# A change to a kernel

A Trainium2 kernel in raw Bass. Each change is traced through the code before it is run; then its result is given, and at the end why.

## The inputs

From the reference program:

~~~python
D_MODEL = 1024
BATCH = 1
SEQ = 256
DEPTH = 2
N_MIXERS = 2
N_LAYERS_A = (DEPTH + 1) // 2
N_LAYERS_B = DEPTH // 2
A_HEADS = 4
A_QK_DIM = D_MODEL // (2 * A_HEADS)
A_V_DIM = D_MODEL // A_HEADS
A_CHUNK = 128
A_HQ = A_HEADS * A_QK_DIM
A_HV = A_HEADS * A_V_DIM
A_IN_COLS = 2 * A_HQ + 2 * A_HV + 2 * A_HEADS
B_HEADS = 8
B_HEAD_DIM = D_MODEL // (2 * B_HEADS)
B_V_DIM = 2 * B_HEAD_DIM
B_ROT_DIM = B_HEAD_DIM // 4
ROPE_THETA = 500000.0
Q_BLOCK = 128
B_IN_COLS = 3 * D_MODEL
N_EXPERTS = 16
N_GROUPS = 4
EXPERTS_PER_GROUP = N_EXPERTS // N_GROUPS
TOP_K = 2
D_EXPERT = 512
MOE_BLOCK = 128
EPS = 1e-6
RW_HEADS = 8
RW_HEAD = 64
RW_DIM = RW_HEADS * RW_HEAD
RW_LORA_W = 64
RW_LORA_A = 64
RW_LORA_G = 128
RW_SPLITS = [RW_DIM, 2 * RW_DIM, 3 * RW_DIM, 3 * RW_DIM + RW_LORA_W,
             3 * RW_DIM + RW_LORA_W + RW_LORA_A]
SG_GROUPS = 4
SG_CHUNK = 128
SG_GROUP_DIM = 128
SG_DIM = SG_GROUPS * SG_GROUP_DIM
AB_IN_DIM = AB_SHIFT_DIM + 2 * SG_DIM
MLA_HEADS = 16
def setup_inputs(seed=0):
    out = dict(first_inputs(seed))
    for name, value in second_inputs(seed + 1).items():
        if name != "x":
            out[name + "_2"] = value
    return out
def setup_inputs(seed=0):
    import zlib
    import numpy as np
    out = dict(_drawn_inputs(seed))
    spreads = {}
    factors = {'a_h_norm': 3.146,
     'b_q_norm': 5.425,
     'b_k_norm': 7.773,
     'b_lam_k1': 2.699,
     'b_lam_k2': 3.351,
     'b_o_norm': 3.678,
     'rw_w2_2': 8.0,
     'rw_a0_2': 2.877,
     'rw_k_k_2': 8.0,
     'rw_k_a_2': 4.887,
     'rw_gn_g_2': 8.0,
     'rw_gn_b_2': 7.707,
     'sg_ln_g_2': 8.0,
     'sg_ln_b_2': 8.0,
     'sg_b_2': 2.749,
     'mla_q_norm_2': 8.0,
     'mla_kv_norm_2': 8.0,
     'moe_b_group_2': 8.0,
     'moe_b_expert_2': 8.0}
    for name, (base, spread) in spreads.items():
        noise = np.random.default_rng([zlib.crc32(name.encode()), seed]).standard_normal(out[name].shape)
        drawn = base * np.exp(spread * noise) if base else spread * noise
        out[name] = jnp.asarray(drawn.astype(out[name].dtype))
    for name, factor in factors.items():
        out[name] = (out[name] * factor).astype(out[name].dtype)
    return out
~~~

## The kernel

This version passes the check below. Parts that the changes do not touch are left out, as marked.

~~~python
from contextlib import ExitStack, contextmanager
import math
import numpy as np
import concourse.bass as bass
from concourse import mybir
F32 = mybir.dt.float32
I32 = mybir.dt.int32
ALU = mybir.AluOpType
ACT = mybir.ActivationFunctionType
AX_X = mybir.AxisListType.X
P = 128
D = 1024
KT = D // P
S = 256
TT = S // P
RING = 6
# ... lines 17 to 28 left out
EPS_COL, LN_EPS_COL, GN_EPS_COL, ONE_COL, WARM_COL = 26, 27, 28, 29, 30
CAP = 64
NARROW = 32
FIXED = 2
# ... lines 33 to 76 left out
    names, at, parts = {}, 0, []
# ... lines 78 to 139 left out
class Chip:
    def __init__(self, nc, t, ctx, cnames):
        self.nc, self.t = nc, t
        def sb(name, shape, dt=F32):
            return ctx.enter_context(nc.sbuf_tensor(name, shape, dt))
        self.ring = sb("ring", [P, RING, SLOT])
        self.X = sb("X", [P, KT, S])
        self.H = sb("H", [P, KT, S])
        self.big = sb("scratch", [P, NBUF * BUF])
        self.B = [self.big[:, i * BUF:(i + 1) * BUF] for i in range(NBUF)]
        self.PS = ctx.enter_context(nc.psum_tensor("PS", [P, 8, BANK], F32))
        self.vec = sb("vec", [P, NVEC])
        self.mod = sb("mod", [P, 96])
        self.small = sb("small", [P, 64])
        self.route = sb("route", [P, 136 + S])
        self.later_in = ctx.enter_context(nc.semaphore("later_in"))
        self.later = 0
        self.left = sb("left", [1, 64], I32)
        self.act_rows = sb("act_rows", [P, 512])
        self.ada_win = sb("ada_windows", [P, KT, 63])
        self.ada_ones = sb("ada_ones", [P, 63])
        self.ident = sb("ident", [P, P])
        self.ones = sb("ones", [P, P])
        self.ones64 = sb("ones64", [P, P])
        self.consts = t["consts"]
        self.cnames = cnames
        self.slot_loaded = [ctx.enter_context(nc.semaphore(f"slot_loaded{i}")) for i in range(RING)]
        self.slot_free = [ctx.enter_context(nc.semaphore(f"slot_free{i}")) for i in range(RING)]
        self.plan = []
        self.used = 0
# ... lines 170 to 175 stand in the diff
        at, _ = VCOL[name]
        return self.vec[:, at + j:at + j + w]
    def const(self, name):
        at, w = self.cnames[name]
        return self.consts[:, at:at + w]
    def row(self, name, j=0, w=None):
        at, ww = RCOL[name]
        w = ww if w is None else w
        return self.t["rows"][0:1, at + j:at + j + w].to_broadcast([P, w])
    def unit(self, u):
        _, a, b = self.plan[u].shape
        return self.ring[:, u % RING, 0:a * b].rearrange("p (a b) -> p a b", b=b)
    def loaded(self, eng, u):
        eng.wait_ge(self.slot_loaded[u % RING], 16 * (u // RING + 1))
    def freed(self, u):
        return self.slot_free[u % RING]
    def load(self, sp, v):
        if v >= len(self.plan) or v in self.dynamic:
            return
        if v >= RING:
            sp.wait_ge(self.slot_free[v % RING], v // RING)
        sp.dma_start(self.unit(v), self.plan[v]).then_inc(self.slot_loaded[v % RING], 16)
    def spare(self, i):
        x, at = self.spare_plan[self.spare_used][i]
# ... lines 200 to 205 left out
    def catch_up(self, sp, most=RING):
        for v in self.pending[:most]:
            self.load(sp, v)
        self.pending = self.pending[most:]
    def refill(self, sp, u0, n):
        for u in range(u0, u0 + n):
            self.load(sp, u + RING)
def w_units(w, widths=None):
    k, n = w.shape
    v = w.rearrange("(k p) n -> p k n", p=P)
    out, at = [], 0
    widths = widths or [min(SLOT // (k // P), n)] * (n // min(SLOT // (k // P), n))
    for b in widths:
        out.append(v[:, :, at:at + b])
        at += b
# ... lines 221 to 227 stand in the diff
    for i, (u, _, _, _) in enumerate(tiles):
        if u is not None:
            last_of[u] = i
    with stage(nc, tag, "chain summed evicted late_evicted aside reply landed") as (
            block, chain, summed, evicted, late_evicted, aside, reply, landed):
        @block.sync
        def _(sp):
# ... lines 235 to 241 stand in the diff
            if i in late:
                eng.wait_ge(late_evicted, sum(j in late for j in range(i + 1)))
            else:
                eng.wait_ge(evicted, sum(j not in late for j in range(i + 1)))
        @block.tensor
        def _(pe):
            seen = -1
            for i, (u, pairs, M, N) in enumerate(tiles):
# ... lines 250 to 264 left out
                last.then_inc(summed, 1)
            if tensor_end:
                tensor_end(pe, aside, reply)
        def evictions(eng):
            link = linker(eng, chain)
            for i, (u, _, M, N) in enumerate(tiles):
# ... lines 271 to 279 left out
                evict(eng, i, C.PS[0:M, i % nb, 0:N]).then_inc(evicted, 1)
# ... lines 281 to 290 left out
        if late or vector:
            @block.vector
            def _(dve):
# ... lines 294 to 296 left out
                for i in sorted(late):
                    dve.wait_ge(summed, i + 1)
                    late_evict(link, i, C.PS[0:tiles[i][2], i % nb, 0:tiles[i][3]]).then_inc(late_evicted, 1)
# ... lines 300 to 302 left out
def cm_tiles(C, u, x, cols=None, m=P, kt=KT, at=0):
    w = C.unit(C.used + u)
    cols = cols or w.shape[2] - at
    return [(u, [(w[:, k, at + j * m:at + (j + 1) * m], x[:, k, :]) for k in range(kt)], m, S)
            for j in range(cols // m)]
def tm_tiles(C, u, x, kt=KT, cols=slice(None)):
    w = C.unit(C.used + u)
# ... lines 310 to 316 stand in the diff
    x = src if center is None else v(center)
    gb = min(2, groups)
    banks = groups // gb
    by_root = floor is not None
    step = 2
    steps = per * gb // step
    with stage(nc, tag, "chain made mean_sum centered squared square_sum logged root scaled landed normed logits") as (
# ... lines 324 to 326 left out
        if loads or ahead or C.pending:
            @block.sync
            def _(sp):
                for dst, s in loads:
                    sp.dma_start(dst, s).then_inc(landed, 16)
# ... lines 332 to 334 left out
                if loads:
                    sp.wait_ge(landed, 16 * len(loads))
        @block.vector
        def _(dve):
            link = linker(dve, chain)
            if before is not None:
                for j in range(groups * per):
                    before(j).then_inc(made, 1)
                dve.wait_ge(made, groups * per)
# ... lines 344 to 369 left out
        def _(act):
            for b in range(banks):
                for i in range(steps):
# ... lines 373 to 375 left out
                    elif before is not None:
                        act.wait_ge(made, j + step)
                    nc.scalar.activation(sq[:, j:j + step, :], x[:, j:j + step, :], ACT.Square).then_inc(squared, 1)
            if by_root:
                warm(C, ACT.Sqrt)
            for b in range(banks):
                o, total = out[:, b * gb:b * gb + gb, :], sums[:, b * gb:b * gb + gb, :]
                act.wait_ge(square_sum, b + 1)
                bias = {} if eps is None else dict(bias=C.small[:, eps:eps + 1])
                nc.scalar.activation(o, total, ACT.Sqrt if by_root else ACT.Ln, scale=1.0 / n, **bias).then_inc(
                    root if by_root else logged, 1)
            if not by_root:
                for b in range(banks):
                    o = out[:, b * gb:b * gb + gb, :]
                    act.wait_ge(logged, b + 1)
                    nc.scalar.activation(o, o, ACT.Exp, scale=-0.5).then_inc(root, 1)
            if affine is not None:
                dst, _, bias = affine
# ... lines 394 to 399 stand in the diff
                act.wait_ge(logits, 1)
                nc.scalar.copy(router.sums(C), C.PS[:, LOGIT_BANK, 0:S])
        @block.tensor
        def _(pe):
            if center is not None:
                for b in range(banks):
                    for g in range(b * gb, b * gb + gb):
                        for j in range(per):
                            if before is not None:
                                pe.wait_ge(made, g * per + j + 1)
# ... lines 410 to 412 left out
            for b in range(banks):
                for g in range(b * gb, b * gb + gb):
                    for j in range(per):
                        tile = g * per + j
                        if tile % step == 0:
                            pe.wait_ge(squared, tile // step + 1)
# ... lines 419 to 424 stand in the diff
                w = P // router.groups
                for k in range(KT):
                    g = k % router.groups
                    pe.wait_ge(normed, k + 1)
                    last = nc.tensor.matmul(C.PS[w * g:w * g + w, LOGIT_BANK, 0:S], router.weights(C, k, w), affine[0][:, k, :],
                                            start=(k == g), stop=(k + router.groups >= KT))
                last.then_inc(logits, 1)
LOGIT_BANK = 6
class Router:
    def __init__(self, outputs, groups, scores=None):
        self.outputs, self.groups, self.scores = outputs, groups, scores
    def weights(self, C, k, w):
        return C.B[8][:, k * self.outputs:k * self.outputs + w]
    def bias(self, C):
# ... lines 439 to 443 left out
def modulated_norm(C, tag, gain, shift, scale, loads=(), before=None, ahead=(), router=None):
# ... lines 445 to 447 left out
    def setup(link):
# ... lines 449 to 452 left out
def layer_norm(C, tag, src, g, b, loads=(), before=None, ahead=(), router=None):
# ... lines 454 to 456 left out
def ada_unit(C, pe, at, u, last_u=23):
# ... lines 458 to 469 left out
        last = C.nc.vector.tensor_scalar(acc, w[:, k, :], c, None, ALU.mult) if k == 0 else \
# ... lines 471 to 476 left out
        last = C.nc.tensor.matmul(C.PS[:, bank, at + j:at + j + 1], fold[:, j * P:(j + 1) * P], C.ones[:, 0:1],
                                  start=True, stop=True)
# ... lines 479 to 483 left out
def begin(C):
    nc, t = C.nc, C.t
    rows = C.B[8][:, 512:1024]
    gain, shift, scale = C.v("norm1", 0, 8), C.mod[:, 0:8], C.mod[:, 8:16]
# ... lines 488 to 568 left out
def add_residual(C, gate):
    def evict(dve, i, ps):
        return C.nc.vector.scalar_tensor_tensor(C.X[:, i, :], ps, gate[:, i:i + 1], C.X[:, i, :], ALU.mult, ALU.add)
    return evict
def add_alpha(C, dst):
    def evict(dve, i, ps):
        return C.nc.vector.scalar_tensor_tensor(dst[:, i, :], C.X[:, i, :], ALPHA, ps, ALU.mult, ALU.add)
    return evict
FILL_BANKS = (6, 7)
class Filler:
    def __init__(self, C, tiles, slots):
        self.C, self.tiles, self.slots = C, tiles, slots
        self.at = self.slot = self.seen = 0
    def place(self, t):
        return self.C.PS[:, FILL_BANKS[t % 2], 0:S]
    def fill(self, pe, made, taken):
        self.slot += 1
        upto = KT * len(self.tiles) * self.slot // self.slots
        while self.at < upto:
            t, k = divmod(self.at, KT)
            u, pairs, _ = self.tiles[t]
            if k == 0:
                if t == 0 or u != self.tiles[t - 1][0]:
                    self.C.loaded(pe, u)
                if t >= 2:
                    pe.wait_ge(taken, t - 1)
            last = self.C.nc.tensor.matmul(self.place(t), *pairs[k], start=(k == 0), stop=(k == KT - 1))
            if k == KT - 1:
                last.then_inc(made, 1)
            self.at += 1
    def made_in(self, slot):
        return len(self.tiles) * slot // self.slots
    def take(self, dve, made, taken, upto):
        while self.seen < upto:
            t = self.seen
            dve.wait_ge(made, t + 1)
            u, _, dst = self.tiles[t]
            if t + 1 == len(self.tiles) or self.tiles[t + 1][0] != u:
                dve.sem_inc(self.C.freed(u), 1)
            self.C.nc.vector.tensor_copy(dst, self.place(t)).then_inc(taken, 1)
            self.seen += 1
def attention(C, tag, items, scale, causal, maps, scores, values, combine, buf, mask, fill=()):
# ... lines 611 to 614 left out
    E = [buf[:, i * W:(i + 1) * W].rearrange("p (m k) -> p m k", m=maps) for i in range(4)]
    at = 4 * W
# ... lines 617 to 622 left out
    ahead = len(first)
    bank = lambda i, w0, w1: C.PS[:, first[i % ahead]:first[i % ahead] + maps, w0:w1]
    filler = Filler(C, fill, 3 * n)
    units = sorted({u for u, _, _ in fill})
    with stage(nc, tag, "chain scored limit expd probs transposed probs_T pv_done out fill_made fill_taken") as (
# ... lines 628 to 711 left out
        def _(act):
            for i in range(n + 4):
# ... lines 714 to 720 left out
                if i >= 4:
# ... lines 722 to 724 left out
                    _, M, _ = values(h, 0)[0]
# ... lines 726 to 728 left out
                if i < n:
                    act.wait_ge(limit, i + 1)
                    if i >= 4:
                        act.wait_ge(transposed, i - 3)
                    for m in range(maps):
                        last = nc.scalar.activation(E[i % 4][:, m, 0:nks[i] * P], C.PS[:, first[i % ahead] + m, 0:nks[i] * P],
                                                    ACT.Exp, bias=mx[i % 4][:, m:m + 1], scale=scale,
# ... lines 736 to 741 stand in the diff
    t, misc = C.t, C.B[4]
    gates = t["a_w_in"].rearrange("(k p) n -> p k n", p=P)[:, :, 3072:3080]
    return [(misc[:, 32 * g:32 * g + 32].rearrange("p (k n) -> p k n", n=4), gates[:, :, 4 * g:4 * g + 4]) for g in range(2)] + [
            (misc[:, 64:64 + 512], C.const("sel")), (misc[:, 576:704], C.const("key_le"))]
# ... lines 746 to 748 left out
def mlstm(C):
    nc = C.nc
    Q, K_ = tiles3(C.B[0], 0, 4), tiles3(C.B[0], 4, 4)
    V = C.B[1].rearrange("p (t v) -> p t v", t=TT)
    O = tiles3(C.B[2])
    NUM = tiles3(C.B[3])
# ... lines 755 to 761 left out
    at = [i for i, x in enumerate(ML_UNITS) if x == "w"]
    tiles = cm_tiles(C, at[0], C.H) + cm_tiles(C, at[1], C.H) + tm_tiles(C, at[2], C.H) + tm_tiles(C, at[3], C.H) \
        + cm_tiles(C, at[4], C.H) + cm_tiles(C, at[5], C.H) \
        + [(None, [(misc[:, 4 * k:4 * k + 36], C.H[:, k, :]) for k in range(KT)], 36, S)]
    def evict(act, i, ps):
# ... lines 767 to 780 left out
        for n, at in enumerate(fold_at):
# ... lines 782 to 848 left out
    with stage(nc, "ml_mix", names) as (block, chain, bcast, scored, lowered, expd, weighted, summed, abs_den, divided, gated,
# ... lines 850 to 881 left out
        def _(act):
# ... lines 883 to 905 left out
            for b in range(2):
                act.wait_ge(square_sum, 2 * b + 2)
                nc.scalar.activation(R4[:, 2 * b:2 * b + 2, :], C.PS[:, 2 * b:2 * b + 2, 0:S], ACT.Ln,
                                     bias=C.small[:, EPS_COL:EPS_COL + 1], scale=1.0 / 256).then_inc(logged, 1)
# ... lines 910 to 947 left out
    tiles = cm_tiles(C, 0, NUM) + cm_tiles(C, 1, NUM)
# ... lines 949 to 953 left out
def diff_attention(C):
    nc = C.nc
    Q, K_ = tiles3(C.B[0]), tiles3(C.B[1])
    V = C.B[2].rearrange("p (t v) -> p t v", t=TT)
    O = tiles3(C.B[3])
# ... lines 959 to 964 left out
    at = [i for i, x in enumerate(DA_UNITS) if x == "w"]
    tiles = sum([cm_tiles(C, u, C.H) for u in at[0:4]], []) + tm_tiles(C, at[4], C.H) + tm_tiles(C, at[5], C.H)
# ... lines 967 to 973 left out
        a, tt = divmod(i - 16, 2)
# ... lines 975 to 1005 left out
    for n, (X, gain) in enumerate(((Q, C.v("b_q_norm")), (K_, C.v("b_k_norm")))):
# ... lines 1007 to 1010 left out
    with ExitStack() as held:
        squared, square_sum, logged, root, normed, scaled, turned, roped, folded, added_up = (
            held.enter_context(nc.semaphore(f"da_{n}")) for n in (
# ... lines 1014 to 1055 left out
        def vector_part(dve, link, evicted, aside, reply, landed):
# ... lines 1057 to 1062 left out
            for cs in (range(4), range(4, 8)):
# ... lines 1064 to 1066 left out
                for c in cs:
                    x, gain, _, r = chunks[c]
# ... lines 1069 to 1084 left out
    def post(link, b):
# ... lines 1086 to 1088 left out
    at = [i for i, x in enumerate(DA_OUT_UNITS) if x == "w"]
# ... lines 1090 to 1105 left out
    project(C, "da_out", cm_tiles(C, at[0], O) + cm_tiles(C, at[1], O), len(DA_OUT_UNITS), add_residual(C, C.mod[:, 64:72]),
            on="dve", loads=moe1_loads(C), vector_at={0: fold_one(0), 1: fold_one(1), 3: fold_one(2), 5: fold_one(3), 8: biased},
# ... lines 1108 to 1112 left out
def mla(C):
# ... lines 1114 to 1116 left out
    V = C.B[4].rearrange("p (t v) -> p t v", t=TT)
    CQ, CKV = tiles3(C.B[5], 0, 2), tiles3(C.B[5], 2, 2)
    kpe = C.B[5][:, 4 * S:5 * S]
    R = tiles3(C.B[5], 5, 2)
    O = tiles3(C.B[6])
# ... lines 1122 to 1124 left out
    WQ = C.big[:, 6 * BUF:8 * BUF].rearrange("p (k h c) -> p k h c", k=2, c=P)
    WK = C.B[8][:, 0:1024].rearrange("p (k c) -> p k c", c=P)
    T = C.B[8][:, 1024:2048].rearrange("p (n h t) -> p n h t", n=2, h=2)
    SQ = C.H[:, :, :].rearrange("p j t -> p (j t)")[:, 0:1024]
    u0 = C.used
    tiles = cm_tiles(C, 0, C.X) + [(None, [(WK[:, k, :], C.X[:, k, :]) for k in range(KT)], P, S)]
# ... lines 1131 to 1145 left out
    def evict(act, i, ps):
# ... lines 1147 to 1150 left out
    def post(link, b):
# ... lines 1152 to 1154 left out
    both = tiles3(C.B[5], 0, 4)
    norm(C, "mla_n", both, 2, 2, C.ones[:, :], 256, EPS_COL, SQ, R, post)
    wkv = C.unit(C.used + 1)
    tiles = [(None, [(WQ[:, k, h, :], CQ[:, k, :]) for k in range(2)], P, S) for h in range(16)]
# ... lines 1159 to 1162 left out
    def evict(act, i, ps):
# ... lines 1164 to 1170 left out
        g, tt = divmod(i - 24, 2)
        return nc.scalar.copy(V[:, tt, g * 512:(g + 1) * 512], ps)
    r, turned = slice(64, 96), slice(96, 128)
    def ropes(dve, link, evicted, aside, reply, landed):
# ... lines 1175 to 1181 left out
        for j in range(8):
            dve.wait_ge(evicted, 2 * j + 2)
# ... lines 1184 to 1186 left out
    XK, XV = tiles3(C.B[8]), C.B[5].rearrange("p (t v) -> p t v", t=TT)
    u0 = C.used
    fill = [(u0 + j // 4, [(C.unit(u0 + j // 4)[:, k, j % 4 * P:(j % 4 + 1) * P], C.H[:, k, :]) for k in range(KT)], XK[:, j, :])
            for j in range(KT)]
    fill += [(u0 + 2, [(C.H[:, k, tt * P:(tt + 1) * P], C.unit(u0 + 2)[:, k, a * S:(a + 1) * S]) for k in range(KT)],
              XV[:, tt, a * S:(a + 1) * S]) for tt in range(TT) for a in range(2)]
    attention(C, "mla_att", [(h, qb) for h in range(16) for qb in range(TT)], 96 ** -0.5, True, 1,
              lambda h, mm, qb, nk: [(QS[h // 8][0:96, h % 8, qb * P:(qb + 1) * P], KS[h // 8][0:96, h % 8, 0:nk * P])],
              lambda h, kb: [(V[:, kb, h * 64:(h + 1) * 64], 64, 0)],
              (lambda h, qb: O[64 * (h % 2):64 * (h % 2) + 64, h // 2:h // 2 + 1, qb * P:(qb + 1) * P], None),
              C.B[7], mask, fill)
# ... lines 1198 to 1223 stand in the diff
        mean_sum, centered, squared, square_sum, logged, root, scaled, normed = (
            held.enter_context(nc.semaphore(f"{tag}_ln_{n}")) for n in (
                "mean_sum", "centered", "squared", "square_sum", "logged", "root", "scaled", "normed"))
        def pe_means(pe, aside, reply):
            for j in range(KT):
                last = nc.tensor.matmul(means, C.ones[:, :], src[:, j, :], start=(j == 0), stop=(j == KT - 1))
            last.then_inc(mean_sum, 1)
        def pe_squares(pe, aside, reply):
            for j in range(KT):
                if j % 2 == 0:
                    pe.wait_ge(squared, j // 2 + 1)
                last = nc.tensor.matmul(squares, C.ones[:, :], sq[:, j, :], start=(j == 0), stop=(j == KT - 1))
            last.then_inc(square_sum, 1)
        def dve_norm(dve, link, evicted, aside, reply, landed):
            dve.wait_ge(mean_sum, 1)
            for j in range(0, KT, 2):
                nc.vector.scalar_tensor_tensor(cen[:, j:j + 2, :], means.unsqueeze(1).to_broadcast([P, 2, S]), -1.0 / D,
                                               src[:, j:j + 2, :], ALU.mult, ALU.add).then_inc(centered, 1)
            dve.wait_ge(centered, KT // 2)
            dve.wait_ge(root, 1)
# ... lines 1244 to 1246 left out
        def act_squares(act, aside, evicted):
            for j in range(0, KT, 2):
                act.wait_ge(centered, j // 2 + 1)
                nc.scalar.activation(sq[:, j:j + 2, :], cen[:, j:j + 2, :], ACT.Square).then_inc(squared, 1)
        def act_root(act, aside, evicted):
            act.wait_ge(square_sum, 1)
            nc.scalar.activation(r, squares, ACT.Ln, bias=C.small[:, LN_EPS_COL:LN_EPS_COL + 1], scale=1.0 / D).then_inc(logged, 1)
            act.wait_ge(logged, 1)
            nc.scalar.activation(r, r, ACT.Exp, scale=-0.5).then_inc(root, 1)
        def act_bias(act, aside, evicted):
            for j in range(KT):
                act.wait_ge(scaled, j + 1)
                nc.scalar.activation(C.X[:, j, :], C.X[:, j, :], ACT.Identity, bias=bias[:, j:j + 1]).then_inc(normed, 1)
        def pe_wait(pe, aside, reply):
            pe.wait_ge(normed, KT)
        if made:
# ... lines 1263 to 1275 stand in the diff
        self.E, self.cap = E, CAP
        self.wide = 4 if E == 16 else 3
        self.first_wide = E == 16
        self.htok = C.B[6].rearrange("p (t d) -> p t d", t=TT)
        self.yacc = tiles3(C.B[7])
        b = C.big[:, 8 * BUF:10 * BUF]
        self.xg = b[:, 0:1024].rearrange("p (k c) -> p k c", k=KT)
        self.yg = b[:, 1024:2048]
        self.gT = b[:, 2048:2048 + S]
        self.gT_next = b[:, 3840:3840 + S]
        self.pick = b[:, 2304:2560].rearrange("p (t c) -> p t c", t=TT)
        self.sil = b[:, 2560:3072]
        self.actT = b[:, 3072:3584].rearrange("p (f c) -> p f c", f=4)
        self.actT_narrow = b[:, 3072:3328].rearrange("p (f c) -> p f c", f=4)
        self.pick_w = b[:, 3584:3840].rearrange("p (t c) -> p t c", t=TT)
        self.act = C.act_rows[:, :]
        w = E + 2
        self.rank = C.route[:, 0:2 * w].rearrange("p (t e) -> p t e", t=TT)
        self.gate = C.route[:, 2 * w:4 * w].rearrange("p (t e) -> p t e", t=TT)
        self.iota = C.route[:, 136:136 + S]
        self.left = C.left[0:1, 0:32]
        self.order = C.left[0:1, 32:32 + E - FIXED]
        self.list_row = C.H[:, :, :].rearrange("p k t -> p (k t)")[0:1, :]
        self.count = self.list_row[:, 544:544 + E]
        self.slots = self.list_row[:, 760:760 + E]
        self.ow_gu = C.big[:, 0:8192]
        self.ow_down = C.big[:, 8192:12288].rearrange("p (k n) -> p k n", k=4)
class Leftover:
    def __init__(self, C, M):
        h = C.H[:, :, :].rearrange("p k t -> p (k t)")
        self.htok = M.htok
        self.pick = h[:, 0:128].rearrange("p (t c) -> p t c", t=TT)
        self.pick_w = h[:, 128:384].rearrange("p (t c) -> p t c", t=TT)
        self.gT_next = h[:, 384:640]
        self.xg = h[:, 640:1152].rearrange("p (k c) -> p k c", k=KT)
# ... lines 1311 to 1331 left out
def route(C, tag, M, X, hier, ahead, sources):
    nc = C.nc
    E, G = M.E, 4
    per = E // G
    router = ROUTER2 if hier else ROUTER1
# ... lines 1337 to 1341 left out
    def take(n, w=None):
        at = o[0]
        o[0] += TT * n
        return b[:, at:at + TT * n].rearrange("p (t n) -> p t n", t=TT)
# ... lines 1346 to 1354 left out
    n, u0 = E - FIXED, C.used
# ... lines 1356 to 1359 left out
    with stage(nc, tag, "chain logits sig chosen ranks ex tokens picked weighed gathered ranked placed ordered") as (
# ... lines 1361 to 1372 left out
        def _(pe):
# ... lines 1374 to 1398 left out
            for k in range(KT):
# ... lines 1400 to 1403 left out
                for tt in range(TT):
                    dst = C.PS[:, k // 4, (k % 4) * P:(k % 4 + 1) * P] if M.first_wide else C.PS[:, 0, 64 * k:64 * k + 64]
# ... lines 1406 to 1530 left out
    live, before, key, one, first = (o1(i) for i in range(5))
# ... lines 1532 to 1553 left out
    for tt in range(TT):
# ... lines 1555 to 1566 left out
def gather(C, M, w, done, rows=None):
# ... lines 1568 to 1570 left out
        for tt in range(TT):
            nc.tensor.matmul(C.PS[:, k // 4, (k % 4) * P:(k % 4) * P + w], M.htok[:, tt, k * P:(k + 1) * P],
                             M.pick[:, tt, 0:w], start=(tt == 0), stop=(tt == 1))
    for tt in range(TT):
        last = nc.tensor.transpose(C.PS[0:rows, 3, tt * P:(tt + 1) * P], M.pick_w[:, tt, 0:rows], C.ident[:, :])
    last.then_inc(done, 1)
def take_gathered(C, M, w, done, rows=None):
# ... lines 1578 to 1582 left out
def row_product(C, x, ws, bank, col=slice(None), ks=None):
# ... lines 1584 to 1594 left out
        for tt in range(TT):
            nc.tensor.matmul(C.PS[:, 0, 64 * k:64 * k + 64], M.htok[:, tt, k * P:(k + 1) * P], M.pick[:, tt, 0:64],
                             start=(tt == 0), stop=(tt == 1))
    for tt in range(TT):
        last = nc.tensor.transpose(C.PS[:, 1, tt * P:(tt + 1) * P], M.pick_w[:, tt, :], C.ident[:, :])
# ... lines 1600 to 1646 left out
        last = nc.tensor.transpose(C.PS[:, bank, f * P:f * P + w], M.act[0:w, f * P:(f + 1) * P], C.ident[0:w, 0:w])
# ... lines 1648 to 1652 left out
        last = nc.tensor.matmul(C.PS[:, bank, j * S:(j + 1) * S], M.yg[0:w, d * P:(d + 1) * P], gT[0:w, :],
                                start=True, stop=True)
# ... lines 1655 to 1661 left out
    E, u0, WIDE = M.E, C.used, M.wide
# ... lines 1663 to 1971 left out
def moe1(C, tag, l):
    t = C.t
    M = Moe(C, 16)
    gu, dn = moe1_rows(t, l)
    src = (lambda e: gu[e, :, 0:4, :], lambda e: gu[e, :, 4:8, :], lambda e: dn[e])
    route(C, tag + "r", M, C.H, False, (2,), src)
    both = M.ow_gu.rearrange("p (k n) -> p k n", k=KT)
# ... lines 1979 to 1981 left out
    def close(k):
# ... lines 1983 to 1985 left out
def moe2(C, tag, l):
    t = C.t
    M = Moe(C, 32)
    g, u, d = moe2_rows(t, l)
    src = (lambda e: g[e], lambda e: u[e], lambda e: d[e])
# ... lines 1991 to 1994 left out
    T = M.yacc
    def close(k):
# ... lines 1997 to 2008 left out
def mixer_ab(C, close):
    nc = C.nc
    B = C.B
# ... lines 2012 to 2015 left out
    MIX = tiles3(B[9])
# ... lines 2017 to 2025 left out
    tiles = cm_tiles(C, 0, C.X) + tm_tiles(C, 1, C.X) + cm_tiles(C, 2, C.X)
# ... lines 2027 to 2032 left out
    def evict(act, i, ps):
# ... lines 2034 to 2062 left out
        both = lambda x: x.unsqueeze(1).to_broadcast([P, TT, 512])
# ... lines 2064 to 2077 left out
        g, tt = divmod(i - first_mix, 2)
# ... lines 2079 to 2081 left out
    def shifts(dve, link, evicted):
        for n in range(3):
            dve.wait_ge(evicted, 12 + 4 * n)
            shift(dve, link, 4 * n, 4, DF[1 + n])
    project(C, "ab_in", tiles, 6, evict, loads=mixer_ab_loads(C), late=late, late_evict=mixed, vector=gate_norm,
            vector_end=shifts, scalar_at={9: gate_root, first_mix + 8: low_rank}, tensor_at={0: whole})
    w2, g2 = B[9][:, 0:512], B[9][:, 512:1024]
    r, k, v = PR[:, 0:4, :], PR[:, 4:8, :], PR[:, 8:12, :]
    A, G = half(B[3], 0), half(B[3], 1)
    LW, CS = half(B[4], 0), half(B[4], 1)
    KK, BV = half(B[5], 0), half(B[5], 1)
    K2, E = half(B[6], 0), half(B[6], 1)
    At, Bt, Kt, Rt = half(B[7], 0), half(B[7], 1), half(B[8], 0), half(B[8], 1)
    RN = half(B[8], 1)
# ... lines 2096 to 2098 left out
    Bs, Ks = BV, K2
    by_chunk = lambda x: x.rearrange("p j (c u) -> p j c u", u=RC)
    to_end = PC.unsqueeze(3).to_broadcast([P, 4, S // RC, RC])
    Btok, Ktok = (B[4][:, i * 1024:(i + 1) * 1024].rearrange("p (t c) -> p t c", t=TT) for i in range(2))
# ... lines 2103 to 2120 stand in the diff
                        last = nc.tensor.transpose(C.PS[:, turned_at[n] + tt, j * P:(j + 1) * P],
                                                   src[:, j, tt * P:(tt + 1) * P], C.ident[:, :])
                last.then_inc(turned, 1)
            low_rank(0, w2[0:64, :], PR[0:64, 12, :])
            for j in range(4):
                if j % 2 == 0:
                    pe.wait_ge(squared, j // 2 + 1)
                last = nc.tensor.matmul(bank_sums[:, j, :], C.ones64[:, :], SQ[:, j, :], start=True, stop=True)
            last.then_inc(square_sum, 1)
# ... lines 2130 to 2143 stand in the diff
                act.wait_ge(scaled_k, 2 * i + 2)
                nc.scalar.activation(SQ[:, 2 * i:2 * i + 2, :], KK[:, 2 * i:2 * i + 2, :], ACT.Square).then_inc(squared, 1)
# ... lines 2146 to 2152 stand in the diff
            act.wait_ge(logged, 1)
            nc.scalar.activation(RN, RN, ACT.Exp, scale=-0.5).then_inc(root, 1)
# ... lines 2155 to 2168 stand in the diff
            for j in range(4):
                nc.vector.tensor_scalar(KK[:, j, :], k[:, j, :], C.v("rw_k_k_2", j), None, ALU.mult).then_inc(scaled_k, 1)
            link(nc.vector.memset(E, 1.0))
            link(nc.vector.memset(flat(E).rearrange("p (n c) -> p n c", c=RC)[:, :, 0:1], 0.0))
            dve.wait_ge(evicted, 4)
            link(nc.vector.tensor_scalar(LW, LW, -math.exp(-0.5), None, ALU.mult))
            link(nc.vector.tensor_tensor_scan(flat(CS), flat(E), flat(LW), 0.0, ALU.mult, ALU.add))
            dve.wait_ge(square_sum, 1)
            nc.vector.tensor_scalar(RN, bank_sums, 1e-24, None, ALU.max).then_inc(floored, 1)
            link(nc.vector.tensor_tensor(LW, CS, LW, ALU.subtract))
            dve.wait_ge(evicted, 8)
# ... lines 2180 to 2185 left out
            last.then_inc(bonus_in, 1)
            dve.wait_ge(root, 1)
            link(nc.vector.tensor_tensor(KK, KK, RN, ALU.mult))
            dve.sem_inc(unit_k, 1)
            link(nc.vector.tensor_tensor(BV, KK, A, ALU.mult))
            dve.wait_ge(expd, 1)
            link(nc.vector.tensor_tensor(Kt, K2, Bt, ALU.mult))
            link(nc.vector.tensor_tensor(Bt, BV, Bt, ALU.mult))
            dve.wait_ge(expd, 2)
            link(nc.vector.tensor_copy(PC, by_chunk(Rt)[:, :, :, RC - 1]))
            nc.vector.tensor_tensor(by_chunk(Bs), by_chunk(Bt), to_end, ALU.mult).then_inc(made, 1)
            nc.vector.tensor_tensor(by_chunk(Ks), by_chunk(Kt), to_end, ALU.mult).then_inc(made, 1)
# ... lines 2198 to 2222 left out
    with stage(nc, "rw_tri", names) as (block, chain, product, ut, um, ot, w_begun, nt, mb, mk, squared, taken, applied, grown,
# ... lines 2224 to 2307 left out
        def _(dve):
            mark, need = marker(dve, chain)
            for tb in range(TT):
# ... lines 2311 to 2335 left out
                for g in range(2):
# ... lines 2337 to 2339 left out
                    ys, ps = Y[:, hs[g], :], bank(bk(tb, 4) + g)
# ... lines 2341 to 2373 left out
    unit = Hf[:, 0:64]
    YT, YI = half(B[8], 0), half(B[1], 1)
# ... lines 2376 to 2482 left out
    def setup(link):
# ... lines 2484 to 2486 left out
    def post(link, b):
        w = slice(2 * b, 2 * b + 2)
        for j in range(2 * b, 2 * b + 2):
            last = nc.vector.scalar_tensor_tensor(YI[:, j, :], YI[:, j, :], C.v("rw_gn_g_2", j), RN[:, j, :], ALU.mult, ALU.mult)
# ... lines 2491 to 2501 stand in the diff
        units = [w for e in range(0, n, 2) for x in parts for w in (x[e], x[e + 1])]
        spare.append(list(zip(units[3:6], buffers)))
        dynamic.update(range(len(plan) + 3, len(plan) + len(units) - 3))
        return units[0:3] + units[6:]
# ... lines 2506 to 2509 left out
    for l in range(2):
        if l == 0:
            plan += mixed(ML_UNITS, iter(w_units(t["a_w_in"][:, 0:3072]))) + w_units(t["a_w_out"])
        else:
            plan += mixed(DA_UNITS, iter(w_units(t["b_w_in"]))) + mixed(DA_OUT_UNITS, iter(w_units(t["b_w_out"])))
        gu, dn = moe1_rows(t, l)
        plan += experts_of((gu[:, :, 0:4, :], gu[:, :, 4:8, :], dn), 16, (1, 2, 0))
# ... lines 2517 to 2529 stand in the diff
    with ExitStack() as ctx:
        C = Chip(nc, t, ctx, cnames)
        C.plan, C.spare_plan, C.dynamic = weight_plan(t)
        begin(C)
        close = None
        for l in range(2):
            mod = C.mod[:, 48 * l:48 * l + 48]
            if l:
                modulated_norm(C, f"n1_{l}", C.v("norm1", 8 * l, 8), mod[:, 0:8], mod[:, 8:16], (), close)
            (mlstm, diff_attention)[l](C)
            modulated_norm(C, f"n2_{l}", C.v("norm2", 8 * l, 8), mod[:, 24:32], mod[:, 32:40], ahead=(0, 1), router=ROUTER1)
# ... lines 2541 to 2548 stand in the diff
        assert C.used == len(C.plan)
        with stage(nc, "end", "stored") as (block, stored):
            @block.sync
# ... lines 2552 to 2606 left out
~~~

## The check

Each version is built for the chip and then run in the instruction-level simulator with its race detector on. The run must end, and the outputs must be finite and agree with the reference within bounds. A version can fail by a data race, a semaphore race, a deadlock, NaN or inf, wrong values, a read of memory that it has not written, or a refusal by the build. The simulator fills memory that was never written with NaN and refuses most reads of bytes that still belong to an earlier tile. The race detector takes semaphore waits and drains, with what follows from them, as order. Queue order serves between TensorE's matmuls and transposes, except in the row-tile case below; on another engine it does not order a compute instruction's write after an earlier compute instruction's read, whatever the distance. It also counts as data races, when nothing orders them, two engines on one PSUM bank and 32-partition quadrant, reads included; two matmuls from different row tiles of one tiling mode into one bank and quadrant; and two Pool instructions in which different Q7 cores both read or both write the same 16 partitions, the cores being counted from each operand's start partition. A wait on an engine's compute instruction covers its earlier compute instructions. Most reads of SBUF or PSUM bytes last written under another tensor's name are refused, padding included.

## Change 1, to the kernel above

~~~diff
--- before.py
+++ after.py
@@ -170,6 +170,7 @@
         self.spare_loaded = [ctx.enter_context(nc.semaphore(f"spare_loaded{i}")) for i in range(3)]
         self.spare_plan = []
         self.dynamic = set()
+        self.values_made = ctx.enter_context(nc.semaphore("values_made"))
         self.pending = []
         self.spare_used = 0
     def v(self, name, j=0, w=1):
@@ -221,7 +222,7 @@
     assert at == n
     return out
 def project(C, tag, tiles, units, evict, on="act", nb=4, loads=(), late={}, late_evict=None,
-            vector=None, vector_end=None, scalar_at={}, tensor_at={}, tensor_end=None, vector_at={}):
+            vector=None, vector_end=None, scalar_at={}, tensor_at={}, tensor_end=None, vector_at={}, refills=None):
     nc = C.nc
     u0 = C.used
     last_of = {}
@@ -235,7 +236,11 @@
             for dst, src in loads:
                 sp.dma_start(dst, src).then_inc(landed, 16)
             C.catch_up(sp)
-            C.refill(sp, u0, units)
+            if refills is None:
+                C.refill(sp, u0, units)
+            else:
+                for v in range(u0 + RING, u0 + RING + refills):
+                    C.load(sp, v)
             if loads:
                 sp.wait_ge(landed, 16 * len(loads))
         def gone(eng, i):
@@ -310,7 +315,7 @@
     return [(u, [(x[:, k, tt * P:(tt + 1) * P], w[:, k, cols]) for k in range(kt)], P, w[:, 0, cols].free_size())
             for tt in range(TT)]
 def norm(C, tag, src, groups, per, mat, n, eps, sq, out, post=None, affine=None, center=None, floor=None,
-         setup=None, loads=(), before=None, ahead=(), router=None):
+         setup=None, loads=(), before=None, ahead=(), router=None, fill=None):
     nc = C.nc
     v = lambda x: x if len(x.shape) == 3 else x.rearrange("p (j t) -> p j t", t=S)
     src, sq = v(src), v(sq)
@@ -394,6 +399,8 @@
                 for k in range(per):
                     act.wait_ge(scaled, k + 1)
                     nc.scalar.activation(dst[:, k, :], dst[:, k, :], ACT.Identity, bias=bias[:, k:k + 1]).then_inc(normed, 1)
+            if fill is not None:
+                fill[1](act)
             if router is not None:
                 if router.scores:
                     table(C, router.scores)
@@ -419,6 +426,8 @@
                         last = nc.tensor.matmul(sums[:, g, :], mat, sq[:, tile, :],
                                                 start=(j == 0), stop=(j == per - 1))
                 last.then_inc(square_sum, 1)
+            if fill is not None:
+                fill[0](pe)
             if router is not None:
                 if loads:
                     pe.wait_ge(landed, 16 * len(loads))
@@ -736,6 +745,34 @@
                                                     accum_out=sm[i % 4][:, m:m + 1])
                     last.then_inc(expd, 1)
     C.used += len(units)
+class MemoryValues:
+    BANKS = (2, 3)
+    def __init__(self, C, units, mem):
+        self.C, self.units, self.mem = C, units, mem
+        self.at = 0
+    def keep(self):
+        return self.C.ring[:, self.mem % RING, KT * S:].rearrange("p (t v) -> p t v", t=TT)
+    def fill(self, pe, n):
+        C, M = self.C, self.C.unit(self.mem)
+        for self.at in range(self.at, self.at + n):
+            t, k = divmod(self.at, KT)
+            a, tt = divmod(t, TT)
+            if self.at == 0:
+                C.loaded(pe, self.mem)
+            if k == 0 and tt == 0:
+                C.loaded(pe, self.units[a])
+            last = C.nc.tensor.matmul(C.PS[:, self.BANKS[tt], :], M[:, k, tt * P:(tt + 1) * P], C.unit(self.units[a])[:, k, :],
+                                      start=(k == 0), stop=(k == KT - 1))
+            if k == KT - 1:
+                last.then_inc(C.values_made, 1)
+        self.at += 1
+    def take(self, act, t):
+        C = self.C
+        a, tt = divmod(t, TT)
+        act.wait_ge(C.values_made, t + 1)
+        C.nc.scalar.copy(self.keep()[:, tt, a * 512:(a + 1) * 512], C.PS[:, self.BANKS[tt], :])
+        if tt == TT - 1:
+            act.sem_inc(C.freed(self.units[a]), 1)
 def tiles3(x, j0=0, n=KT):
     return x[:, j0 * S:(j0 + n) * S].rearrange("p (j t) -> p j t", t=S)
 def mlstm_loads(C):
@@ -1198,26 +1235,26 @@
     T = tiles3(C.B[0])
     project(C, "mla_out", cm_tiles(C, 0, O) + cm_tiles(C, 1, O), 2, add_alpha(C, T), on="dve")
     return T
-def cross_attention_loads(C):
-    return [(tiles3(C.B[5]), C.t["mem_T"])]
-def cross_attention(C, tag, src, gain, bias, made=False):
+def cross_attention(C, tag, src, gain, bias, begun=None):
     nc = C.nc
     Q, O = tiles3(C.B[1]), tiles3(C.B[4])
-    M, K_, V = (C.H[:, :, :], tiles3(C.B[8]), C.B[5]) if made else (tiles3(C.B[5]), tiles3(C.B[2]), C.B[3])
-    V = V.rearrange("p (t v) -> p t v", t=TT)
-    units = 3 if made else 6
-    tiles = [] if made else cm_tiles(C, 0, M) + cm_tiles(C, 1, M) + tm_tiles(C, 2, M)
-    keys = 0 if made else 8
-    tiles += tm_tiles(C, units - 3, M)
+    made = begun is None
+    if made:
+        M, K_, V = C.H[:, :, :], tiles3(C.B[8]), C.B[5].rearrange("p (t v) -> p t v", t=TT)
+        units, n_values = 3, 2
+        tiles = tm_tiles(C, 0, M)
+    else:
+        M, K_, V = C.unit(begun.mem), tiles3(C.B[2]), begun.keep()
+        units, n_values = 7, 1
+        tiles = tm_tiles(C, 1, M)[1:] + cm_tiles(C, 2, M) + cm_tiles(C, 4, M)
     first_q = len(tiles)
     tiles += cm_tiles(C, units - 2, C.X) + cm_tiles(C, units - 1, C.X)
     def evict(act, i, ps):
-        if i < keys:
-            return nc.scalar.copy(K_[:, i, :], ps)
+        if i < n_values:
+            return nc.scalar.copy(V[:, TT - n_values + i, 512:1024], ps)
         if i >= first_q:
             return nc.scalar.copy(Q[:, i - first_q, :], ps)
-        a, tt = divmod(i - first_q + 4, 2)
-        return nc.scalar.copy(V[:, tt, a * 512:(a + 1) * 512], ps)
+        return nc.scalar.copy(K_[:, i - n_values, :], ps)
     cen, sq, r = tiles3(C.B[6]), tiles3(C.B[7]), C.B[9][:, 0:S]
     means, squares = C.PS[:, 4, 0:S], C.PS[:, 5, 0:S]
     with ExitStack() as held:
@@ -1263,13 +1300,17 @@
             at = dict(tensor_at={0: pe_means, 1: pe_squares, first_q: pe_wait}, scalar_at={0: act_squares, 1: act_root, 2: act_bias})
         else:
             at = dict(tensor_at={1: pe_means, 3: pe_squares, first_q: pe_wait}, scalar_at={1: act_squares, 3: act_root, 5: act_bias})
-        project(C, tag + "in", tiles, units, evict, vector=dve_norm, **at)
+        project(C, tag + "in", tiles, units, evict, vector=dve_norm, refills=None if made else 3, **at)
     attention(C, tag + "att", [(h, qb) for h in range(4) for qb in range(TT)], 256 ** -0.5, False, 1,
               lambda h, mm, qb, nk: [(Q[:, 2 * h + k, qb * P:(qb + 1) * P], K_[:, 2 * h + k, :]) for k in range(2)],
               lambda h, kb: [(V[:, kb, h * 256 + x * P:h * 256 + (x + 1) * P], P, x) for x in range(2)],
               (lambda h, qb: O[:, 2 * h:2 * h + 2, qb * P:(qb + 1) * P], None), C.B[6], None)
     T = tiles3(C.B[0])
-    project(C, tag + "out", cm_tiles(C, 0, O) + cm_tiles(C, 1, O), 2, add_alpha(C, T), on="dve")
+    at = {}
+    if not made:
+        C.pending = list(range(begun.mem + RING, C.used + RING))
+        at = dict(vector_at={0: lambda dve, link, aside, reply: dve.sem_inc(C.freed(begun.mem), 1)})
+    project(C, tag + "out", cm_tiles(C, 0, O) + cm_tiles(C, 1, O), 2, add_alpha(C, T), on="dve", **at)
     return T
 class Moe:
     def __init__(self, C, E):
@@ -2103,18 +2144,19 @@
     Htok, Vtok = (B[2][:, i * 1024:(i + 1) * 1024].rearrange("p (t c) -> p t c", t=TT) for i in range(2))
     SQ = At
     banks = lambda at: C.PS[:, at:at + 2, :].rearrange("p b (h t) -> p (b h) t", t=S)
-    bank_sums, bank_bonus = banks(4), banks(0)
-    turned_at = (6, 2, 4)
-    names = "chain scaled_k squared square_sum floored logged root unit_k summed evicted bonus_in bonus expd made turned"
+    bank_sums, bank_bonus, bank_rank = banks(4), banks(0), banks(0)
+    turned_at = (6, 6, 4)
+    values = MemoryValues(C, (C.used + 2, C.used + 3), C.used + 5)
+    names = "chain scaled_k squared square_sum floored logged root unit_k summed evicted bonus_in bonus expd made turned v_taken"
     with stage(nc, "rw_prep", names) as (block, chain, scaled_k, squared, square_sum, floored, logged, root, unit_k, summed, evicted,
-                                         bonus_in, bonus, expd, made, turned):
+                                         bonus_in, bonus, expd, made, turned, v_taken):
         @block.tensor
         def _(pe):
             def low_rank(j0, lhsT, rhs):
                 for j in range(4):
                     if j0 + j >= 4:
                         pe.wait_ge(evicted, j0 + j - 3)
-                    nc.tensor.matmul(C.PS[:, j, 0:S], lhsT[:, j * P:(j + 1) * P], rhs, start=True, stop=True).then_inc(summed, 1)
+                    nc.tensor.matmul(bank_rank[:, j, :], lhsT[:, j * P:(j + 1) * P], rhs, start=True, stop=True).then_inc(summed, 1)
             def turn(n, src):
                 for tt in range(TT):
                     for j in range(4):
@@ -2130,14 +2172,21 @@
             low_rank(4, w2[64:128, :], PR[64:128, 12, :])
             low_rank(8, g2, PR[:, 13, :])
             turn(0, v)
+            values.fill(pe, 7)
             pe.wait_ge(evicted, 12)
             pe.wait_ge(bonus_in, 1)
             for j in range(4):
                 last = nc.tensor.matmul(bank_bonus[:, j, :], C.ones64[:, :], E[:, j, :], start=True, stop=True)
             last.then_inc(bonus, 1)
-            for n, src in ((1, Bs), (2, Ks)):
-                pe.wait_ge(made, n)
-                turn(n, src)
+            values.fill(pe, 5)
+            pe.wait_ge(v_taken, 1)
+            pe.wait_ge(made, 1)
+            turn(1, Bs)
+            values.fill(pe, 1)
+            pe.wait_ge(floored, 1)
+            pe.wait_ge(made, 2)
+            turn(2, Ks)
+            values.fill(pe, 3)
         @block.scalar
         def _(act):
             for i in range(2):
@@ -2146,7 +2195,7 @@
             for n, (dst, bias) in enumerate(((LW, "rw_w0_2"), (A, "rw_a0_2"))):
                 for j in range(4):
                     act.wait_ge(summed, 4 * n + j + 1)
-                    nc.scalar.activation(dst[:, j, :], C.PS[:, j, 0:S], ACT.Sigmoid, bias=C.v(bias, j)).then_inc(evicted, 1)
+                    nc.scalar.activation(dst[:, j, :], bank_rank[:, j, :], ACT.Sigmoid, bias=C.v(bias, j)).then_inc(evicted, 1)
             table(C, LOG_EXP)
             act.wait_ge(floored, 1)
             nc.scalar.activation(RN, RN, ACT.Ln).then_inc(logged, 1)
@@ -2155,14 +2204,18 @@
             nc.scalar.activation(Bt, CS, ACT.Exp, scale=-1.0).then_inc(expd, 1)
             for j in range(4):
                 act.wait_ge(summed, 8 + j + 1)
-                nc.scalar.copy(G[:, j, :], C.PS[:, j, 0:S]).then_inc(evicted, 1)
+                nc.scalar.copy(G[:, j, :], bank_rank[:, j, :]).then_inc(evicted, 1)
             act.wait_ge(unit_k, 1)
             nc.scalar.activation(Rt, CS, ACT.Exp).then_inc(expd, 1)
             nc.scalar.activation(At, LW, ACT.Exp).then_inc(expd, 1)
             act.wait_ge(expd, 3)
             for n, dst in enumerate((Vtok, Btok, Ktok)):
                 act.wait_ge(turned, n + 1)
-                nc.scalar.copy(dst, C.PS[:, turned_at[n]:turned_at[n] + 2, :])
+                last = nc.scalar.copy(dst, C.PS[:, turned_at[n]:turned_at[n] + 2, :])
+                if n == 0:
+                    last.then_inc(v_taken, 1)
+                    values.take(act, 0)
+            values.take(act, 1)
         @block.vector
         def _(dve):
             link = linker(dve, chain)
@@ -2491,11 +2544,11 @@
         link(last)
         link(nc.vector.tensor_tensor(YI[:, w, :], YI[:, w, :], BON[:, w, :], ALU.add))
         nc.vector.tensor_tensor(MIX[:, w, :], YI[:, w, :], G[:, w, :], ALU.mult)
-    norm(C, "rw_gn", YT, 4, 1, C.ones64[:, :], 64, GN_EPS_COL, B[7][:, 0:1024], RN, post, center=YI, setup=setup)
+    norm(C, "rw_gn", YT, 4, 1, C.ones64[:, :], 64, GN_EPS_COL, B[7][:, 0:1024], RN, post, center=YI, setup=setup,
+         fill=(lambda pe: values.fill(pe, 8), lambda act: values.take(act, 2)))
     T = tiles3(B[0])
-    project(C, "ab_out", cm_tiles(C, 0, MIX) + cm_tiles(C, 1, MIX), 2, add_alpha(C, T), on="dve",
-            loads=cross_attention_loads(C))
-    return T
+    project(C, "ab_out", cm_tiles(C, 0, MIX) + cm_tiles(C, 1, MIX), 2, add_alpha(C, T), on="dve")
+    return T, values
 def weight_plan(t):
     plan, spare, dynamic = [], [], set()
     def experts_of(parts, n, buffers):
@@ -2517,13 +2570,17 @@
     for l in range(2):
         if l == 0:
             w = w_units(t["ab_w_in_2"], [512, 512, 512, 256, 512, 512])
+            xa = w_units(t["xa_wkv_2"][0])
             plan += w[4:6] + w[3:4] + w[0:3] + w_units(t["ab_w_out_2"])
+            plan += xa[2:4] + xa[0:1] + [t["mem_T"]] + xa[1:2]
         else:
             w = t["mla_w_in_2"]
             plan += w_units(w[:, 0:512]) + [w.rearrange("(k p) n -> p k n", p=P)[:, :, 448:544]]
             plan += w_units(t["mla_wq_b_2"]) + w_units(t["mla_wkv_b_2"])
             plan += w_units(t["xa_wkv_2"][l])[0:3] + w_units(t["mla_w_out_2"])
-        plan += w_units(t["xa_wkv_2"][l])[3 * l:] + w_units(t["xa_wq_2"][l]) + w_units(t["xa_wo_2"][l])
+        if l:
+            plan += w_units(t["xa_wkv_2"][l])[3:]
+        plan += w_units(t["xa_wq_2"][l]) + w_units(t["xa_wo_2"][l])
         plan += experts_of(moe2_rows(t, l), 32, (2, 0, 1))
     return plan, spare, dynamic
 def two_blocks(nc, t, cnames, out):
@@ -2541,8 +2598,8 @@
             close = moe1(C, f"moe1_{l}", l)
         for l in range(2):
             gb = lambda n: (C.v(f"ln{n}_g_2", 8 * l, 8), C.v(f"ln{n}_b_2", 8 * l, 8))
-            T = mla(C) if l else mixer_ab(C, close)
-            T = cross_attention(C, f"xa{l}", T, *gb(1), l > 0)
+            T, begun = (mla(C), None) if l else mixer_ab(C, close)
+            T = cross_attention(C, f"xa{l}", T, *gb(1), begun)
             layer_norm(C, f"ln2_{l}", T, *gb(2), moe2_loads(C, l), ahead=(0,), router=ROUTER2)
             T, last = moe2(C, f"moe2_{l}", l)
             layer_norm(C, f"ln3_{l}", T, *gb(3), (), last)
~~~

### Trace

1. Hunks in diff order.
- `Chip` gains the semaphore `values_made`.
- `project` gains `refills`, replacing `C.refill(sp, u0, units)` by loads of `u0+RING ..`.
- `norm` gains `fill`: an ACT call before the router part and a PE call after the square sums.
- `MemoryValues` is new: PSUM banks 2 and 3, and ring slot `mem % 6`, floats 2048 onward.
- `cross_attention` takes `begun`. The first block then has 7 units, 1 value tile, 8 key tiles and 8 query tiles. `xaout` sets `C.pending` and frees the memory unit.
- `rw_prep`: `bank_rank = banks(0)`, `turned_at = (6, 6, 4)`, new `v_taken`, four fills, two takes. `low_rank` and its ACT readers move from `C.PS[:, j, 0:S]` to `bank_rank[:, j, :]`.
- `rw_gn` gets 8 fill matmuls and `take 2`.
- The weight plan is reordered, with `mem_T` as a unit. `two_blocks` passes `begun`.

2. Unit numbers. Let the mixer start at b. The plan is b..b+5 in-projection, b+6 and b+7 `ab_w_out`, b+8 and b+9 `xa[2]`, `xa[3]`, b+10 `xa[0]`, b+11 `mem_T`, b+12 `xa[1]`, b+13 and b+14 `wq`, b+15 and b+16 `wo`. In `rw_prep`, `C.used` = b+6, so `C.used + 2`, `+ 3` and `+ 5` name b+8, b+9 and b+11. These match. In `cross_attention`, `C.used` = b+8; indices 1, 2, 4, 5, 6 name `xa[3]`, `xa[0]`, `xa[1]`, `wq`, `wq`. They match as well.

3. Are the fill units loaded early enough? The `ab_in` refill loads b+6..b+11 as b..b+5 are freed. `fill` waits `C.loaded(pe, self.mem)` at 0 and on `units[a]` at each a. No cycle is visible.

4. Slot size. `min(SLOT // (k // P), n)` gives 512-wide units, so SLOT is 4096 floats. `mem_T` takes 8·256 = 2048 and `keep()` takes the other 2048 as 2×1024. They do not overlap.

5. Frees. b+8 is freed by `take(act, 1)` after `values_made` reaches 2, and has no project tile, hence once. b+9 has tile 0 of `xa0in` as its last use; `take(2)` has tt = 0 and does not free it. b+11 is freed in `xaout`. Loads: `refills=3` gives b+14, b+15, b+16, needing b+8, b+9, b+10. `pending` is range(b+17, b+21), needing b+11..b+14. The `xaout` refill then gives b+21 and b+22. Every unit is loaded once. The call form of `vector_at` stands in lines left out.

6. Fill count: 7+5+1+3 = 16, two tiles, in `rw_prep`; 8 more make tile t=2, (a 0→1, tt 0), in `rw_gn`. The remaining tile (a=1, tt=1) is `tm_tiles(C, 1, M)[1:]`, evicted to `V[:, 1, 512:1024]`. All four quarters of V are written. `self.at` after the loop is last+1, so 7, 12, 13, 16, 24.

7. Can `rw_prep` lock? PE waits `v_taken`, which ACT gives after `turned` 1 and `expd` 3; `expd` 3 needs `unit_k`, from DVE after `root`, and `summed` up to 12, which precede turn 0. `made` comes from DVE after `expd` 2. Nothing on PE before `turn(0, v)` needs `v_taken`. No cycle in the printed lines.

8. Banks 6 and 7 are now used twice: `turn(1, Bs)` follows `pe.wait_ge(v_taken, 1)`, which is on the copy of Vtok itself. Banks 4 and 5 for turn 2 follow `floored`, the DVE read of `bank_sums`. Both are ordered.

9. Now `bank_rank`. `banks(0)` is `C.PS[:, 0:2, :]` viewed as four 256-float pieces: j=0 and j=1 lie in bank 0 (floats 0:256 and 256:512), j=2 and j=3 in bank 1. Earlier each j had a bank of its own. Question: is ACT's read of piece 0 kept apart from PE's write of piece 1?
PE in `low_rank(0, ...)`: matmul 0 writes bank 0, `summed` becomes 1; for j=1 the guard `if j0 + j >= 4` is false, so no wait, and matmul 1 writes bank 0, partitions 0..127.
ACT: the squares wait on `scaled_k` from DVE, then `act.wait_ge(summed, 4 * n + j + 1)` with n=0, j=0 is a wait for 1, followed by `activation(dst[:, 0, :], bank_rank[:, 0, :], ...)`, a read of bank 0.
Nothing makes ACT wait for `summed` 2, nor PE for `evicted` 1 before matmul 1. `scaled_k` is raised by DVE copies of k and carries no PE progress. The read and the write are therefore unordered in one bank and in all four quadrants. The Trainium skill's PSUM page says a TensorE write against a ScalarE read of the same bank and quadrant collides even at disjoint columns.

10. Second group: `low_rank(4, ...)`, j=0, waits `evicted` 1 and writes bank 0 while ACT may be reading piece 1 of bank 0 for `evicted` 2. In the middle, j=2 waits `evicted` 3 and writes bank 1 while piece 3 is read. The last group, j0+j = 8, waits `evicted` 5 and writes bank 0 with piece 1 of A still to be read. The waits were right for four banks and are one eviction short for two pieces per bank.

11. Row tiles. `w2[0:64, :]` gives matmuls 0..3 on rows 0..63, and `w2[64:128, :]` gives 4..7 on rows 64..127. Matmul 1 and matmul 4 both write bank 0. Matmul 4's wait, `evicted` 1, leads back only to `summed` 1, so matmul 1 is not covered; queue order does not serve across row tiles. The waits on `squared` between them lead to DVE and ACT work, not to matmul 1. A second conflict of the same origin.

12. Remaining places. `bank_bonus` in banks 0 and 1 follows `evicted` 12. Fills in banks 2 and 3 no longer meet the low-rank pieces. Whether the `rw_gn` sums avoid bank 2 stands in lines left out. The freeing of the memory unit in `xaout` depends on the hidden stage and call order.

13. Forecast. The unit order, ring counts and value quarters hold. The halved bank layout of `bank_rank` puts an ACT read and a PE write on bank 0 with no wait between them, beginning with the first eviction of `rw_prep`, and the order is missing on every schedule. That comes before anything in `rw_gn` or the cross attention. A data race, as a PSUM bank conflict, is expected.

Verdict before the run: it fails with a data race (chance of passing: 5 in 100).

### Result

The version failed with a data race.

~~~text
PsumBankConflict: PSUM bank conflict (core 0): Activation READ(PS) and the earlier PE WRITE(PS) both use PSUM bank 0, partitions 0-31, and nothing orders them: the earlier instruction is PE instruction #2539 and engine Activation is only synchronized with PE instructions through #2538.
Prior Instruction I-7986 :  PE Matmult out=[dt.float32@PS_set+256:[[4096, 128], [1, 256]]] in=[dt.float32@scratch_set+3072:[[20480, 64], [1, 256]], dt.float32@scratch_set+18560:[[20480, 64], [1, 128]]] start_tensor_calc=True stop_tensor_calc=True tile_size=(64, 128) tile_position=(0, 0)  update:S[rw_prep_summed]++1
Current Instruction I-8070 : ACT Activation wait:S[rw_prep_summed]>=1 out=[dt.float32@scratch_set+8192:[[20480, 128], [1, 256]]] in=[dt.float32@PS_set:[[4096, 128], [1, 256]], dt.float32@vec_set+161:[[291, 128], [1, 1]], 1, 0] func=ActivationFunctionType.Sigmoid  update:S[rw_prep_evicted]++1
~~~

## Trying a fix

Steps 9 to 11 found it: PE #2539 is matmul 1 (`PS_set+256`, bank 0), while ACT's read of piece 0 waits only for `summed` 1, #2538. A repair can hand over whole two-piece banks in both directions; the `G` loop then needs it too.

~~~diff
--- before.py
+++ after.py
@@ -2155,6 +2155,6 @@
             def low_rank(j0, lhsT, rhs):
                 for j in range(4):
-                    if j0 + j >= 4:
-                        pe.wait_ge(evicted, j0 + j - 3)
+                    if j0 >= 4 and j % 2 == 0:
+                        pe.wait_ge(evicted, j0 + j - 2)
                     nc.tensor.matmul(bank_rank[:, j, :], lhsT[:, j * P:(j + 1) * P], rhs, start=True, stop=True).then_inc(summed, 1)
             def turn(n, src):
@@ -2195,5 +2195,5 @@
             for n, (dst, bias) in enumerate(((LW, "rw_w0_2"), (A, "rw_a0_2"))):
                 for j in range(4):
-                    act.wait_ge(summed, 4 * n + j + 1)
+                    act.wait_ge(summed, 4 * n + j // 2 * 2 + 2)
                     nc.scalar.activation(dst[:, j, :], bank_rank[:, j, :], ACT.Sigmoid, bias=C.v(bias, j)).then_inc(evicted, 1)
             table(C, LOG_EXP)
@@ -2204,5 +2204,5 @@
             nc.scalar.activation(Bt, CS, ACT.Exp, scale=-1.0).then_inc(expd, 1)
             for j in range(4):
-                act.wait_ge(summed, 8 + j + 1)
+                act.wait_ge(summed, 8 + j // 2 * 2 + 2)
                 nc.scalar.copy(G[:, j, :], bank_rank[:, j, :]).then_inc(evicted, 1)
             act.wait_ge(unit_k, 1)
~~~

ACT reads a bank only after both its matmuls; PE rewrites it after both evictions, at `evicted` 2, 4, 6 and 8. Matmul 4 thereby also follows matmul 1 across the row tiles. Each awaited pair is issued before any wait on its evictions, so no cycle arises. Banks 2 and 3 stay free for the fills. The main remaining risk is a hidden second fault in `rw_gn`, whose bank layout is left out, or in `xaout`; a pass is more likely than not. Chance of passing: 71 in 100.

The patched version passed the check.

The pass confirms that handing over whole banks orders ACT and PE in banks 0 and 1, and matmul 4 after matmul 1. It cures the fault and keeps the change; the patched version was not run on a chip. The overlap that it removes, of one piece's eviction with a matmul on the other piece of its bank, is the fault itself. The `G` wait and the `evicted` guard were not tested alone.

## Why change 1 failed

The deciding rule comes from the check: a PE write and an ACT read of one PSUM bank and 32-partition quadrant must be ordered, whatever the columns. Before the change, `C.PS[:, j, 0:S]` gave each piece a bank of its own, and that protected the same waits.

The Trainium skill's PSUM page measures this pairing as a hardware collision with wrong reads, even at disjoint columns, so a chip is exposed. The reported pair may miss in time, as ACT squares first (not run). Likelier is matmul 4, which goes ahead just as ACT reads piece 1 (not run).

The trace in hindsight. Step 9 decided it. One slip there: "`scaled_k` is raised by DVE copies of k"; the instruction is a `tensor_scalar` with `ALU.mult` by `rw_k_k_2`. The conclusion stands. Step 5 overlooks `dynamic`: the experts begin at b+17 and `experts_of` marks units from b+20 on, so `load` returns at once for b+20, b+21 and b+22, and `pending` really loads only b+17 to b+19. This does not touch the fault.

Step 11's second fault, matmuls 1 and 4 from different row tiles in bank 0, was not reported by the failing run. The patched version orders the two: matmul 4 waits for `evicted` 2, which leads back to `summed` 2.

Steps 5 and 12 left the memory unit's free and the `rw_gn` banks to lines left out. The patched version keeps both as the change wrote them and passed the check; the lines left out are still not read.

To carry over. When matmul outputs that had a PSUM bank each are packed two to a bank, recount every wait by bank. Where the pieces share a quadrant, the read of one piece by another engine and each matmul's write to the other piece must be ordered, one way or the other. Here the patch makes each read wait for both writes of its bank, and the next write wait for both reads. Where the matmuls use different row tiles of one tiling mode, check also that a wait or an explicit drain orders their writes to the shared bank and quadrant.
